# A change to a kernel

A Trainium2 kernel in Tile. Each change is traced through the code before it is run; then its result is given, and at the end why.

## The inputs

From the reference program:

~~~python
D_MODEL = 2048
BATCH = 1
SEQ = 256
DEPTH = 2
CHUNK = 64
Q_BLOCK = 128
N_MIXERS = 2
CONV_WIDTH = 31
N_HEADS = 16
QK_NOPE_DIM = 128
QK_ROPE_DIM = 64
V_HEAD_DIM = 128
Q_LORA_RANK = 512
KV_LORA_RANK = 512
D_FF = 4 * D_MODEL
ROPE_THETA = 10000.0
NORM_EPS = 1e-6
LN_EPS = 1e-5
N_CONV_LAYERS = (DEPTH + 1) // 2
N_MLA_LAYERS = DEPTH // 2
kernel_name = "hybrid_conformer_conv_mla_sqrelu_trunk"
_drawn_inputs = setup_inputs
def setup_inputs(seed: int = 0) -> dict:
    key = jax.random.key(seed)
    ks = iter(jax.random.split(key, 32))
    f32 = jnp.float32
    def dense(shape, fan_in):
        return jax.random.normal(next(ks), shape, f32) * (fan_in ** -0.5)
    def gain(shape):
        return 1.0 + 0.02 * jax.random.normal(next(ks), shape, f32)
    def bias(shape):
        return 0.02 * jax.random.normal(next(ks), shape, f32)
    Nc, Nm, D = N_CONV_LAYERS, N_MLA_LAYERS, D_MODEL
    x = jax.random.normal(next(ks), (BATCH, SEQ, D), f32)
    positions = jnp.broadcast_to(jnp.arange(SEQ, dtype=jnp.int32)[None, :], (BATCH, SEQ))
    return {
        "x": x,
        "positions": positions,
        "norm_mixer_g": gain((DEPTH, D)),
        "norm_mlp_g": gain((DEPTH, D)),
        "conv_w_pw1": dense((Nc, D, 2 * D), D),
        "conv_b_pw1": bias((Nc, 2 * D)),
        "conv_w_dw": dense((Nc, CONV_WIDTH, D), CONV_WIDTH),
        "conv_b_dw": bias((Nc, D)),
        "conv_ln_g": gain((Nc, D)),
        "conv_ln_b": bias((Nc, D)),
        "conv_w_pw2": dense((Nc, D, D), D),
        "conv_b_pw2": bias((Nc, D)),
        "mla_w_in": dense((Nm, D, Q_LORA_RANK + KV_LORA_RANK + QK_ROPE_DIM), D),
        "mla_q_norm_g": gain((Nm, Q_LORA_RANK)),
        "mla_kv_norm_g": gain((Nm, KV_LORA_RANK)),
        "mla_w_q_up": dense((Nm, Q_LORA_RANK, N_HEADS * (QK_NOPE_DIM + QK_ROPE_DIM)), Q_LORA_RANK),
        "mla_w_kv_up": dense((Nm, KV_LORA_RANK, N_HEADS * (QK_NOPE_DIM + V_HEAD_DIM)), KV_LORA_RANK),
        "mla_w_o": dense((Nm, N_HEADS * V_HEAD_DIM, D), N_HEADS * V_HEAD_DIM),
        "mlp_w1": dense((DEPTH, D, D_FF), D),
        "mlp_w2": dense((DEPTH, D_FF, D), D_FF),
        "final_norm_g": gain((D,)),
    }
def setup_inputs(seed=0):
    import zlib
    import numpy as np
    out = dict(_drawn_inputs(seed))
    spreads = {}
    factors = {'norm_mixer_g': 4.019,
     'conv_b_pw1': 4.105,
     'conv_ln_g': 3.94,
     'conv_ln_b': 4.626,
     'conv_b_pw2': 2.671,
     'mla_q_norm_g': 8.0,
     'mla_kv_norm_g': 8.0,
     'final_norm_g': 2.905}
    for name, (base, spread) in spreads.items():
        noise = np.random.default_rng([zlib.crc32(name.encode()), seed]).standard_normal(out[name].shape)
        drawn = base * np.exp(spread * noise) if base else spread * noise
        out[name] = __import__('jax').numpy.asarray(drawn.astype(out[name].dtype))
    for name, factor in factors.items():
        out[name] = (out[name] * factor).astype(out[name].dtype)
    return out
~~~

## The kernel

This version passes the check below. Parts that the changes do not touch are left out, as marked.

~~~python
import math
from contextlib import ExitStack
from fractions import Fraction
import concourse.bass as bass
import concourse.tile as tile
from concourse import mybir
from concourse._compat import with_exitstack
from concourse.masks import make_identity
F32 = mybir.dt.float32
F32R = mybir.dt.float32r
BF16 = mybir.dt.bfloat16
I32 = mybir.dt.int32
AF = mybir.ActivationFunctionType
ALU = mybir.AluOpType
AX = mybir.AxisListType
P = 128
D = 2048
KC = D // P
T = 2
S = T * P
FF = 4 * D
NB = 512
NNB = D // NB
W = 31
PAD = W - 1
H = 16
DN = 128
DR = 64
DV = 128
QR = 512
KR = 512
CHUNK = 64
HALVES = 2
PAD_CONST = 24
PAD_SMALL = 32
PAD_RIGHT = 48
PAD_KV = 8
PAD_O = 56
WB = 6
LOOK = WB // 2 - 1
PE_TAPS = (3, 3, 3, 3)
PE_MORE = (3, 16)
LEAD = 4
REST = (16, 12)
N_WARM = 14
N_WARM_LN = (8, 26, 14)
EPS = 1e-6
LN_EPS = 1e-5
SCALE = (DN + DR) ** -0.5
NEG = -1.0e30
TWO_PI = 2.0 * math.pi
def two_pi_parts(n, bits=6):
    rest = Fraction("6.283185307179586476925286766559005768394338798750")
    parts, lsb = [], Fraction(1, 8)
    for _ in range(n):
        q = (rest // lsb) * lsb
        parts.append(float(q))
        rest -= q
        lsb /= 1 << bits
    return parts
PI_PARTS = two_pi_parts(9)
# ... lines 62 to 88 left out
):
    nc = tc.nc
    PSUM = bass.MemoryType.PSUM
    const = ctx.enter_context(tc.tile_pool(name="const", bufs=1))
    main = ctx.enter_context(tc.tile_pool(name="main", bufs=1))
    wpool = ctx.enter_context(tc.tile_pool(name="wpool", bufs=2))
    small = ctx.enter_context(tc.tile_pool(name="small", bufs=2))
    psum, psum_cx = {}, [ExitStack()]
    def repool(name, **banks):
        psum_cx[0].close()
        psum_cx[0] = ExitStack()
        for kind, n in banks.items():
            psum[kind] = psum_cx[0].enter_context(tc.tile_pool(name=kind + name, bufs=n, space=PSUM, reuse_waits="tile"))
    ctx.callback(lambda: psum_cx[0].close())
    const.tile([P, PAD_CONST], F32, name="pad_const")
    small.tile([P, PAD_SMALL], F32, tag="pad_small", name="pad_small", bufs=1)
    edge = ctx.enter_context(tc.tile_pool(name="edge", bufs=1, side="right"))
    pad_right = edge.tile([P, PAD_RIGHT], F32, name="pad_right")
    nc.gpsimd.memset(pad_right, 0.0)
    uid = [0]
    def nm(s):
        uid[0] += 1
        return f"{s}_{uid[0]}"
    def acc_tile():
        return psum["acc"].tile([P, NB], F32, tag="acc", name=nm("acc"))
    def tr_tile():
        return psum["tr"].tile([P, NB], F32, tag="tr", name=nm("tr"))
    def load(srcs, nj):
        raw = wpool.tile([P, nj, sum(src.shape[-1] for src in srcs)], F32, tag="raw", name=nm("raw"), bufs=3)
        at = 0
        for src in srcs:
            nc.sync.dma_start(raw[:, :, at : at + src.shape[-1]], src)
            at += src.shape[-1]
        return raw
    def split_half(raw, h, eng):
        _, nj, cols = raw.shape
        js = slice(h * nj // 2, (h + 1) * nj // 2)
        hi = wpool.tile([P, nj // 2, cols], F32R, tag="hi", name=nm("hi"), bufs=WB)
        lo = wpool.tile([P, nj // 2, cols], F32R, tag="lo", name=nm("lo"), bufs=WB)
        nc.scalar.activation(hi, raw[:, js, :], AF.Copy)
        eng.tensor_tensor(lo, raw[:, js, :], hi.bitcast(F32), op=ALU.subtract)
        return hi, lo
    def split(raw, eng):
        half = raw.shape[1] // 2
        parts = [split_half(raw, h, eng) for h in range(2)]
        def at_j(j):
            hi, lo = parts[j // half]
            return hi[:, j % half, :], lo[:, j % half, :]
        return at_j
    def load_split(srcs, nj):
        return split(load(srcs, nj), nc.vector)
    def rows(w, k0, nk, c0, n):
        return w[k0 * P : (k0 + nk) * P, c0 : c0 + n].rearrange(
            "(j p) n -> p j n", p=P
        )
    def mm3(ps, sh, sl, mh, ml, start, stop):
        nc.tensor.matmul(ps, sh, mh, start=start, stop=False)
        nc.tensor.matmul(ps, sl, mh, start=False, stop=False)
        nc.tensor.matmul(ps, sh, ml, start=False, stop=stop)
    def hi_part(ps, hi, scale=1.0):
        nc.scalar.activation(hi, ps, AF.Copy, scale=scale)
    def lo_part(ps, hi, lo, scale=None):
        if scale is None:
            nc.vector.tensor_tensor(lo, ps, hi.bitcast(F32), op=ALU.subtract)
        else:
            nc.vector.scalar_tensor_tensor(
                out=lo, in0=ps, scalar=scale, in1=hi.bitcast(F32), op0=ALU.mult, op1=ALU.subtract
            )
    def rsqrt(ms, n, eps, name):
        v = small.tile([P, n], F32, tag=f"v{name}", name=nm("v"))
        y = small.tile([P, n], F32, tag=f"y{name}", name=nm("y"))
        t = small.tile([P, n], F32, tag=f"t{name}", name=nm("t"))
        nc.vector.tensor_scalar(v, ms, scalar1=eps, scalar2=None, op0=ALU.add)
        nc.scalar.activation(t, v, AF.Sqrt)
        nc.vector.reciprocal(y, t)
        nc.vector.tensor_tensor(t, y, y, op=ALU.mult)
        nc.vector.tensor_tensor(t, t, v, op=ALU.mult)
        nc.vector.tensor_scalar(t, t, scalar1=-0.5, scalar2=1.5, op0=ALU.mult, op1=ALU.add)
        nc.vector.tensor_tensor(y, y, t, op=ALU.mult)
        return y
    def warm(fn):
        w = small.tile([P, 1], F32, tag="warm", name=nm("warm"))
        nc.scalar.activation(w, ident[:, 0:1], fn)
    def keep_warm(src, n):
        pt = acc_tile()
        for i in range(n):
            nc.tensor.transpose(pt[:, i % 4 * P : (i % 4 + 1) * P], src, ident)
    def rms_rstd(ssq, n_parts, dim, name):
        ms = small.tile([P, T], F32, tag=f"ms{name}", name=nm("ms"))
        if n_parts > 1:
            nc.vector.tensor_reduce(ms, ssq, axis=AX.X, op=ALU.add)
            nc.vector.tensor_scalar(ms, ms, scalar1=1.0 / dim, scalar2=None, op0=ALU.mult)
        else:
            nc.vector.tensor_scalar(ms, ssq[:, :, 0], scalar1=1.0 / dim, scalar2=None, op0=ALU.mult)
        return rsqrt(ms, T, EPS, name)
    def to_T(src, k0, hi, lo, gain, pt=None):
        pt = pt if pt is not None else tr_tile()
        for j in range(2):
            for t in range(T):
                nc.tensor.transpose(
                    pt[:, j * S + t * P : j * S + (t + 1) * P],
                    src[:, t, (k0 + j) * P : (k0 + j + 1) * P],
                    ident,
                )
        ps = [pt[:, j * S : (j + 1) * S] for j in range(2)]
        for j in range(2):
            hi_part(ps[j], hi(k0 + j), gain[:, k0 + j : k0 + j + 1])
        for j in range(2):
            lo_part(ps[j], hi(k0 + j), lo(k0 + j), gain[:, k0 + j : k0 + j + 1])
    repool("c", acc=4, tr=2, sum=2)
    xs = main.tile([P, T, D], F32, name="xs")
# ... lines 200 to 207 left out
    ident = const.tile([P, P], F32, name="ident")
    make_identity(nc, ident)
    def stage_rows(pool, srcs, queue):
        stage = pool.tile([P, P], F32, tag="stage", name=nm("stage"), bufs=6)
        at = 0
        for v, r in srcs:
            queue.dma_start(stage[at : at + r, :], v.rearrange("a (c p) -> (a c) p", p=P))
            at += r
        return stage
    def turn(dst, stage):
        n = dst.shape[-1]
        pt = tr_tile()
        nc.tensor.transpose(pt[:, :n], stage[:n, :], ident[:n, :n])
        nc.vector.tensor_copy(dst, pt[:, :n])
    n_vecs, n_vecs2 = (sum(r for _, r in v) for v in (vec_rows, vec_rows2))
    vecs = const.tile([P, n_vecs], F32, name="vecs")
    vecs2 = const.tile([P, n_vecs2], F32, name="vecs2")
# ... lines 225 to 229 left out
    def right_pool(name, bufs):
        xt_cx[0].close()
        xt_cx[0] = ExitStack()
        return xt_cx[0].enter_context(tc.tile_pool(name=name, bufs=bufs, side="right", reuse_waits="tile"))
    ctx.callback(lambda: xt_cx[0].close())
    def open_xt(name):
        pool = right_pool(name, 1)
        xt[:] = [
            pool.tile([P, KC // NNB, 2 * S], F32R, name=nm("xt")) for _ in range(NNB)
        ]
# ... lines 240 to 243 left out
    scratch = main.tile([P, NB], F32, name="scratch")
    xh_kt = lambda k, t: xh(k)[:, t * P : (t + 1) * P]
    xl_kt = lambda k, t: xl(k)[:, t * P : (t + 1) * P]
    def residual_stage(last, gain, r_scale=None):
        ssq = small.tile([P, T, NNB], F32, tag="ssq", name=nm("ssq")) if last else None
        def add(n, ps, t):
            sl = slice(n * NB, (n + 1) * NB)
            if r_scale is None:
                nc.vector.tensor_tensor(xs[:, t, sl], ps[t], xs[:, t, sl], op=ALU.add)
            else:
                nc.vector.scalar_tensor_tensor(
                    out=xs[:, t, sl], in0=ps[t], scalar=r_scale[:, t : t + 1], in1=xs[:, t, sl],
                    op0=ALU.mult, op1=ALU.add,
                )
        def prepare(n, only=None):
            sl = slice(n * NB, (n + 1) * NB)
            if last:
                if gain is not None:
                    for j in range(2):
                        to_T(xs, 4 * n + 2 * j, xh, xl, gain)
                for t in range(T) if only is None else [only]:
                    nc.scalar.activation(scratch, xs[:, t, sl], AF.Square, accum_out=ssq[:, t, n : n + 1])
        return ssq, add, prepare
    def product_A(w, k_lo, nk, hi, lo, add, prepare, blocks=range(NNB), due=(), finish=None, before=None):
        due = list(due)
        for n in blocks:
            ps = [acc_tile() for _ in range(T)]
            n_end = 3 if finish is not None and n == blocks[-1] else 0
            wjs = []
            def products(u, t):
                for j in range(4):
                    k = 4 * u + j
                    mm3(ps[t], hi(k, t), lo(k, t), *wjs[u](j), k == 0, k == nk - 1)
            for u in range(nk // 4):
                wjs.append(load_split([rows(w, k_lo + 4 * u, 4, n * NB, NB)], 4))
                if u < nk // 4 - n_end:
                    for j in range(4):
                        k = 4 * u + j
                        for t in range(T):
                            mm3(ps[t], hi(k, t), lo(k, t), *wjs[u](j), k == 0, k == nk - 1)
                while due:
                    prepare(due.pop(0))
                if u == 0 and n_end:
                    before()
            if n_end:
                for t in range(T):
# ... lines 290 to 293 left out
                    finish(t)
            else:
                for t in range(T):
                    add(n, ps, t)
                due.append(n)
        while due:
            prepare(due.pop(0))
    def mlp(layer, ssq, next_gain, finish=None, before=None):
        with ExitStack() as cx:
            mp = cx.enter_context(tc.tile_pool(name=f"mp{layer}", bufs=1, reuse_waits="tile"))
            nkh = FF // P // HALVES
            r2 = small.tile([P, T], F32, tag="r2", name=nm("r2"))
            nssq = None
            for hf in range(HALVES):
                hh, hl = [], []
                for g in range(nkh // 4):
                    ps = [acc_tile() for _ in range(4)]
# ... lines 311 to 320 left out
                    gh = mp.tile([P, 4, S], F32R, tag="gh", name=nm("gh"), bufs=nkh // 4)
                    gl = mp.tile([P, 4, S], F32R, tag="gl", name=nm("gl"), bufs=nkh // 4)
                    for b2 in range(2):
                        v = mp.tile([P, 2, S], F32, tag="v", name=nm("v"), bufs=2)
                        for b in range(2):
                            o = ps[2 * b2 + b]
                            nc.scalar.activation(v[:, b, :], o[:, S:], AF.Copy)
                            nc.vector.tensor_tensor(v[:, b, :], o[:, :S], v[:, b, :], op=ALU.add)
                        nc.vector.scalar_tensor_tensor(out=v, in0=v, scalar=0.0, in1=v, op0=ALU.max, op1=ALU.mult)
                        bs = slice(2 * b2, 2 * b2 + 2)
                        nc.scalar.activation(gh[:, bs, :], v, AF.Copy)
                        nc.vector.tensor_tensor(gl[:, bs, :], v, gh[:, bs, :].bitcast(F32), op=ALU.subtract)
                    hh.append(gh)
                    hl.append(gl)
                if hf == 0:
                    r = rms_rstd(ssq, NNB, D, "n")
                    nc.vector.tensor_tensor(r2, r, r, op=ALU.mult)
                nssq, add, prepare = residual_stage(hf == HALVES - 1, next_gain, r2)
                product_A(
                    mlp_w2[layer],
                    hf * nkh,
                    nkh,
                    lambda k, t: hh[k // 4][:, k % 4, t * P : (t + 1) * P],
                    lambda k, t: hl[k // 4][:, k % 4, t * P : (t + 1) * P],
                    add,
                    prepare,
                    finish=(lambda t: finish(nssq, t)) if finish is not None and hf == HALVES - 1 else None,
                    before=lambda: before(nssq),
                )
            return nssq
    with ExitStack() as cx:
        cv = cx.enter_context(tc.tile_pool(name="cv", bufs=1, reuse_waits="tile"))
        cv2 = cx.enter_context(tc.tile_pool(name="cv2", bufs=2, reuse_waits="tile"))
# ... lines 354 to 357 left out
        NW = W * KC // 4
        w_dw = const.tile([P, W * KC], F32, name="w_dw")
        vecs_rows = stage_rows(cv, vec_rows, nc.scalar)
        xn = cv.tile([P, T, D], F32, tag="tok", name="xn")
        b2 = cv.tile([P, D], F32, name="b2")
        cn = cv.tile([P, T, D], F32, tag="tok", name="cn")
        sh = cv.tile([P, KC, S], F32R, name="sh")
        sl_ = cv.tile([P, KC, S], F32R, name="sl_")
        stats = cv.tile([P, T, KC // 2, 6], F32, name="stats")
        UC = 2
        NU = UC * KC
        raws, wjs = {}, {}
        def conv_load(n):
            if n < NU:
                c, k = n // UC, n % UC * 8
                raws[n] = load(
                    [rows(conv_w_pw1[0], k, 8, c * P, P), rows(conv_w_pw1[0], k, 8, D + c * P, P)], 8
                )
            elif n < NU + KC // 2:
                raws[n] = load([rows(conv_w_pw2[0], 2 * (n - NU), 2, 0, 2 * NB)], 2)
        def conv_half(n, h):
            if n < NU + KC // 2:
                wjs[n, h] = split_half(raws[n], h, nc.gpsimd if 0 < n + h and n < NU + 2 else nc.vector)
        def conv_split(n):
            conv_half(n, 0)
            conv_half(n, 1)
        def conv_w(n, j):
            half = raws[n].shape[1] // 2
            hi, lo = wjs[n, j // half]
            return hi[:, j % half, :], lo[:, j % half, :]
        def conv_mm(c, k0, nk=4):
            for k in range(k0, k0 + nk):
                wh, wl = conv_w(UC * c + k // 8, k % 8)
                for b in range(2):
                    bs = slice(b * P, (b + 1) * P)
                    o = pss[c][b][:, :S]
                    nc.tensor.matmul(o, wh[:, bs], xh(k), start=k == 0, stop=False)
                    nc.tensor.matmul(o, wh[:, bs], xl(k), start=False, stop=False)
                    nc.tensor.matmul(o, wl[:, bs], xh(k), start=False, stop=k == KC - 1)
        pss, ubs, pcs, cas, cts = {}, {}, {}, {}, {}
        n_pe = lambda c: 0 if c == 0 else PE_TAPS[c % 4] + {KC - 2: PE_MORE[0], KC - 1: PE_MORE[1]}.get(c, 0)
        rest = lambda c: {KC - 2: REST[1], KC - 1: 0}.get(c, REST[0])
        tap = lambda c, w: w_dw[:, w * KC + c : w * KC + c + 1]
        def sum_tile():
            return psum["sum"].tile([P, NB], F32, tag="sum", name=nm("sum"))
        def glu(c):
            ub = ubs[c] = cv2.tile([P, PAD + S], F32, tag="ub", name=nm("ub"), bufs=3)
            nc.gpsimd.memset(ub[:, 0:PAD], 0.0)
            sg = cv2.tile([P, S], F32, tag="sg", name=nm("sg"))
            va, ga = pss.pop(c)
            nc.scalar.activation(sg, ga[:, :S], AF.Sigmoid, bias=b_pw1[:, KC + c : KC + c + 1])
            nc.vector.scalar_tensor_tensor(
                out=ub[:, PAD:], in0=va[:, :S], scalar=b_pw1[:, c : c + 1], in1=sg, op0=ALU.add, op1=ALU.mult
            )
        def diag(c, w):
            dg = cv2.tile([P, P], F32, tag="dg", name=nm("dg"), bufs=16)
            nc.scalar.activation(dg, ident, AF.Copy, scale=tap(c, w))
            return dg
        def pe_taps(c, dgs):
            pc = pcs[c] = sum_tile()[:, :S]
            for w in range(n_pe(c)):
                if w == len(dgs):
                    dgs.append(diag(c, w))
                nc.tensor.matmul(pc, dgs[w], ubs[c][:, w : w + S], start=w == 0, stop=w == n_pe(c) - 1)
            left[c] = list(range(n_pe(c), W))
            if 0 < c < KC - 1:
                nc.scalar.activation(pc, pc, AF.Identity, bias=b_dw[:, c : c + 1])
            elif c:
                pcs[c], last_sum[:] = acc_tile()[:, :S], [pc]
        left, last_sum = {}, []
        def ca_part(c):
            if c // 2 not in cas:
                cas[c // 2] = cv2.tile([P, 2, S], F32, tag="ca", name=nm("ca"))
            return cas[c // 2][:, c % 2, :]
        def dve_tap(c):
            w = left[c].pop(0)
            out = pcs[c]
            if c in (0, KC - 1) and w == n_pe(c):
# ... lines 436 to 438 left out
                )
                return
            if c == KC - 1:
                if not left[c]:
                    half = cv2.tile([P, S], F32, tag="half", name=nm("half"), bufs=1)
# ... lines 444 to 446 left out
                    nc.vector.tensor_tensor(ca_part(c), last_sum[0], half, op=ALU.add)
                    return
            elif not left[c]:
                out = ca_part(c)
# ... lines 451 to 453 left out
        def dve_taps(c, rest, fill):
            n = 0
            while len(left[c]) > rest or left.get(c - 1):
                if left.get(c - 1):
                    dve_tap(c - 1)
                if n < LEAD and c < KC - 1 and left.get(c - 1):
                    if fill:
                        fill.pop(0)()
                elif len(left[c]) > rest:
                    dve_tap(c)
                n += 1
            while fill:
                fill.pop(0)()
        def to_tokens(c):
            if c % 2 == 0:
                cts[c // 2] = tr_tile()
            ct = cts[c // 2]
            for t in range(T):
                q = 2 * t + c % 2
                nc.tensor.transpose(
                    ct[:, q * P : (q + 1) * P], cas[c // 2][:, c % 2, t * P : (t + 1) * P], ident
                )
        def ln_stats(c):
            fill = []
            if c % 2 == 1:
                ct = cts.pop(c // 2)
                for t in range(T):
                    fill.append(
                        lambda t=t: nc.vector.bn_stats(stats[:, t, c // 2, :], ct[:, t * S : (t + 1) * S])
                    )
                fill.append(lambda: nc.scalar.activation(
                    cn[:, :, (c - 1) * P : (c + 1) * P], ct.rearrange("p (t n) -> p t n", t=T), AF.Copy
                ))
            return fill
        conv_load(0)
        conv_load(1)
        w_rows = []
        for i in range(4):
            w_rows.append(cv.tile([P, P], F32, tag="stage", name=nm("stage"), bufs=6))
# ... lines 493 to 497 left out
        with tc.manual_schedule():
            warm(AF.Sqrt)
            xst = cv.tile([P, NNB, 6], F32, name="xst")
            xsq = cv.tile([P, 2], F32, name="xsq")
            xmv = cv.tile([P, 2], F32, name="xmv")
            ms0 = cv.tile([P, T], F32, name="ms0")
            for h in range(2):
                hs = slice(h * D // 2, (h + 1) * D // 2)
                nc.scalar.activation(xn[:, 1, hs], xs[:, 1, hs], AF.Square, accum_out=xsq[:, h : h + 1])
            for n in range(NNB):
                nc.vector.bn_stats(xst[:, n, :], xs[:, 0, n * NB : (n + 1) * NB])
# ... lines 509 to 517 left out
            def norm0(n):
                for t in range(T):
                    nc.vector.tensor_scalar(
                        xn[:, t, n * NB : (n + 1) * NB], xs[:, t, n * NB : (n + 1) * NB],
                        scalar1=r0[:, t : t + 1], scalar2=None, op0=ALU.mult,
                    )
            def turn0(n):
                for j in range(2):
                    pt = acc_tile() if n == 2 else sum_tile() if n == 1 else None
                    to_T(xn, 4 * n + 2 * j, xh, xl, g_mix[0], pt)
            for n in range(NNB):
# ... lines 529 to 550 left out
            for c in range(1, KC + 1):
                n = UC * c
                conv_load(n + 3)
                glu(c - 1)
                fills += ln_stats(c - 4) if c > 3 else []
                fill, fills = fills[: 1 + c % 2], fills[1 + c % 2 :]
                if c < KC:
# ... lines 558 to 574 left out
                if 2 <= c < 2 + T * NNB:
                    t, i = divmod(c - 2, NNB)
                    sl = slice(i * NB, (i + 1) * NB)
                    nc.gpsimd.tensor_tensor(xs[:, t, sl], xs[:, t, sl], b2[:, sl], op=ALU.add)
            warm(AF.Sqrt)
            keep_warm(ident, N_WARM_LN[0])
# ... lines 581 to 587 left out
            mv = small.tile([P, T, 2], F32, tag="mv", name=nm("mv"))
# ... lines 589 to 594 left out
            def ln_norm(jj):
                ks = slice(2 * jj * P, (2 * jj + 2) * P)
                for t in range(T):
                    nc.vector.tensor_scalar(
                        cn[:, t, ks], cn[:, t, ks], scalar1=mv[:, t, 0:1], scalar2=rl[:, t : t + 1],
                        op0=ALU.subtract, op1=ALU.mult,
                    )
            def ln_swish(jj):
# ... lines 603 to 616 left out
                ks = slice(2 * jj, 2 * jj + 2)
                nc.scalar.activation(sh[:, ks, :], sp, AF.Copy)
                nc.vector.tensor_tensor(sl_[:, ks, :], sp, sh[:, ks, :].bitcast(F32), op=ALU.subtract)
            sh_kt = lambda k, t: sh[:, k, t * P : (t + 1) * P]
            sl_kt = lambda k, t: sl_[:, k, t * P : (t + 1) * P]
            NP = KC // 2
            for jj in range(3):
# ... lines 624 to 641 left out
        ssq, add, prepare = residual_stage(True, g_mlp[0])
# ... lines 643 to 646 left out
    HR = DR // 2
    with tc.tile_pool(name="rt", bufs=1, reuse_waits="tile") as rt:
        pos_i = rt.tile([P, T], I32, name="pos_i")
        nc.scalar.dma_start(pos_i, positions[0].rearrange("(t p) -> p t", p=P))
        pos = rt.tile([P, T], F32, name="pos")
        nc.vector.tensor_copy(pos, pos_i)
        fr = rt.tile([P, HR], F32, name="fr")
        nc.scalar.dma_start(fr, inv_freq[0:1, :].partition_broadcast(P))
        an = rt.tile([P, T, HR], F32, name="an")
        for t in range(T):
            nc.vector.tensor_scalar(an[:, t, :], fr, scalar1=pos[:, t : t + 1], scalar2=None, op0=ALU.mult)
        MAGIC = 1.5 * 2.0**23
        BIG = 2048.0
        k1 = rt.tile([P, T, HR], F32, name="k1")
        k2 = rt.tile([P, T, HR], F32, name="k2")
        an2 = rt.tile([P, T, HR], F32, name="an2")
        def turns(dst, src, unit):
            nc.vector.tensor_scalar(
                dst, src, scalar1=1.0 / (TWO_PI * unit), scalar2=MAGIC, op0=ALU.mult, op1=ALU.add
            )
            nc.vector.tensor_scalar(dst, dst, scalar1=MAGIC, scalar2=unit, op0=ALU.subtract, op1=ALU.mult)
        def off(dst, src, k, i):
            nc.vector.scalar_tensor_tensor(
                out=dst, in0=k, scalar=-PI_PARTS[i], in1=src, op0=ALU.mult, op1=ALU.add
            )
        turns(k1, an, BIG)
# ... lines 673 to 686 left out
        off(an, an, k2, 4)
        off(an, an, k1, 8)
        nc.vector.tensor_scalar(
            an, an, scalar1=3.1415925, scalar2=-3.1415925, op0=ALU.min, op1=ALU.max
        )
        sin = const.tile([P, T, HR], F32, name="sin")
        cos = const.tile([P, T, HR], F32, name="cos")
        nc.scalar.activation(sin, an, AF.Sin)
        nc.scalar.activation(an2, an, AF.Abs)
        nc.vector.tensor_scalar(an2, an2, scalar1=-1.0, scalar2=math.pi / 2, op0=ALU.mult, op1=ALU.add)
        nc.scalar.activation(cos, an2, AF.Sin)
    ssq = mlp(0, ssq, g_mix[1])
    with ExitStack() as cx:
        at = cx.enter_context(tc.tile_pool(name="at", bufs=1, reuse_waits="tile"))
        at2 = cx.enter_context(tc.tile_pool(name="at2", bufs=2, reuse_waits="tile"))
        def rope(dst, src, t, nh):
            a, b = src[:, :, 0:HR], src[:, :, HR:DR]
            cb = cos[:, t : t + 1, :].broadcast_to([P, nh, HR])
            sb = sin[:, t : t + 1, :].broadcast_to([P, nh, HR])
            m = [at2.tile([P, 4, HR], F32, tag=f"m{i}", name=nm("m"), bufs=1)[:, :nh, :] for i in range(4)]
            nc.vector.tensor_tensor(m[0], a, cb, op=ALU.mult)
            nc.vector.tensor_tensor(m[1], b, sb, op=ALU.mult)
            nc.vector.tensor_tensor(m[2], b, cb, op=ALU.mult)
            nc.vector.tensor_tensor(m[3], a, sb, op=ALU.mult)
            nc.vector.tensor_tensor(dst[:, :, 0:HR], m[0], m[1], op=ALU.subtract)
            nc.vector.tensor_tensor(dst[:, :, HR:DR], m[2], m[3], op=ALU.add)
        HG = 4
        NG = H // HG
        DQ = DN + DR
        NKV = (KR + DR) // 2
        NJ = 4
        wq4 = mla_w_q_up[0].rearrange("(j p) (h n) -> p j h n", p=P, n=DQ)
        units, pieces = [], {}
        def unit(key, srcs, shape):
            pieces[key] = len(units)
            units.append((srcs, shape))
        for u in range(KC // 2):
            unit(("kv", u), [rows(mla_w_in[0], 2 * u, 2, QR, 2 * NKV)], [P, 2, 2 * NKV])
        for u in range(KC // 4):
            unit(("q", u), [rows(mla_w_in[0], 4 * u, 4, 0, QR)], [P, 4, QR])
        def kv_unit(g, i):
            unit(("kvu", g, i), [rows(mla_w_kv_up[0], 0, NJ, (g * HG + 2 * i) * (DN + DV), 2 * (DN + DV))],
                 [P, NJ, 2 * (DN + DV)])
        def q_units(g):
            hs = slice(g * HG, (g + 1) * HG)
            unit(("qn", g), [wq4[:, j : j + 1, hs, :DN] for j in range(NJ)], [P, NJ, HG * DN])
            unit(("qp", g), [wq4[:, j : j + 1, hs, DN:] for j in range(NJ)], [P, NJ, HG * DR])
        for g in range(NG):
            if g == 0:
                kv_unit(g, 0)
                kv_unit(g, 1)
                q_units(g)
            else:
                q_units(g)
                kv_unit(g, 0)
                kv_unit(g, 1)
        for m in range(H // 2):
            unit(("o", m), [rows(mla_w_o[0], 2 * m, 2, 0, 2 * NB)], [P, 2, 2 * NB])
        raws, parts = {}, {}
        def u_load(n):
            if n < len(units):
                srcs, shape = units[n]
                raw = raws[n] = wpool.tile(shape, F32, tag="raw", name=nm("raw"), bufs=3)
                for i, src in enumerate(srcs):
                    dst = raw if len(srcs) == 1 else raw[:, i : i + 1, :]
                    if len(src.shape) == 4:
                        dst = dst.rearrange("p j (h n) -> p j h n", h=src.shape[2])
                    nc.sync.dma_start(dst, src)
        def u_split(n, h):
            if n < len(units):
                parts[n, h] = split_half(raws[n], h, nc.vector)
        def w_at(key, j):
            n = pieces[key]
            half = units[n][1][1] // 2
            hi, lo = parts[n, j // half]
            return hi[:, j % half, :], lo[:, j % half, :]
        def start_unit(key, h):
            n = pieces[key]
            pending.append((n + LOOK, h))
        pending = []
        def prefetch(n=9):
            while pending and n > 0:
                n -= 1
                u, h = pending.pop(0)
                u_split(u, h)
                if h == 1:
                    u_load(u + 3)
        pad_kv = at.tile([P, PAD_KV], F32, name="pad_kv")
        nc.gpsimd.memset(pad_kv, 0.0)
        kvh = at.tile([P, KR // P, S], F32R, name="kvh")
        kvl = at.tile([P, KR // P, S], F32R, name="kvl")
        qh = at.tile([P, QR // P, S], F32R, name="qh")
        ql = at.tile([P, QR // P, S], F32R, name="ql")
        kpA = at.tile([P, S], F32R, name="kpA")
        kpB = at.tile([P, S], F32R, name="kpB")
        qpB = [at.tile([P, HG, S], F32R, name=f"qpB{i}") for i in range(2)]
        mk, mq = scratch[:, :S], scratch[:, S:]
        for m in (mk, mq):
            nc.vector.memset(m[DR:, :], 0.0)
        for t in range(T):
            row = slice(DR + t * (P - DR) // 2, DR + t * (P - DR) // 2 + 1)
            nc.vector.memset(mk[row, (t + 1) * P - CHUNK : (t + 1) * P], NEG)
            nc.vector.memset(mq[row, t * P : t * P + CHUNK], 1.0)
        nc.scalar.activation(kpB[DR:, :], mk[DR:, :], AF.Copy)
        for i in range(2):
            for j in range(HG):
                nc.scalar.activation(qpB[i][DR:, j, :], mq[DR:, :], AF.Copy)
        pad_o = at.tile([P, PAD_O], F32, name="pad_o")
        nc.gpsimd.memset(pad_o, 0.0)
        oh = at.tile([P, H, S], F32R, name="oh")
        ol = at.tile([P, H, S], F32R, name="ol")
        kvh_k, kvl_k, qh_k, ql_k = (lambda k, a=a: a[:, k, :] for a in (kvh, kvl, qh, ql))
        def squares(src, dim):
            sq = small.tile([P, T, 1], F32, tag="sq", name=nm("sq"))
            for t in range(T):
                nc.scalar.activation(scratch, src[:, t, :dim], AF.Square, accum_out=sq[:, t, :])
            return sq
        def normed(src, dim, sq):
            rr = rms_rstd(sq, 1, dim, "m")
            for t in range(T):
                nc.vector.tensor_scalar(
                    src[:, t, :dim], src[:, t, :dim], scalar1=rr[:, t : t + 1], scalar2=None, op0=ALU.mult
                )
        gp = []
        kTs, vvs, qTs, qps, qpAs = {}, {}, {}, {}, {}
        def parts_tile(tag):
            return [gp[0].tile([P, HG, S], F32R, tag=tag + c, name=nm(tag + c)) for c in "hl"]
        def in_parts(o, parts, i):
            hi_part(o, parts[0][:, i, :])
            lo_part(o, parts[0][:, i, :], parts[1][:, i, :])
        def kv_piece(g, i, c):
            key = ("kvu", g, i)
            if i == 0 and c == 0:
                kTs[g] = parts_tile("kT")
                vvs[g] = gp[0].tile([P, T, HG * DV], F32, tag="vv", name=nm("vv"))
            if c < 2:
                start_unit(key, c)
            po = acc_tile()
            if c < 2:
                o = po[:, :S]
                ns = slice(c * (DN + DV), c * (DN + DV) + DN)
                for j in range(NJ):
                    wh, wl = w_at(key, j)
                    nc.tensor.matmul(o, wh[:, ns], kvh[:, j, :], start=j == 0, stop=False)
                    nc.tensor.matmul(o, wh[:, ns], kvl[:, j, :], start=False, stop=False)
                    nc.tensor.matmul(o, wl[:, ns], kvh[:, j, :], start=False, stop=j == NJ - 1)
                in_parts(o, kTs[g], 2 * i + c)
            else:
                t = c - 2
                ts = slice(t * P, (t + 1) * P)
                o = po[:, : 2 * DV].rearrange("p (h n) -> p h n", h=2)
                for j in range(NJ):
                    wh, wl = (a.rearrange("p (h n) -> p h n", h=2)[:, :, DN:] for a in w_at(key, j))
                    mm3(o, kvh[:, j, ts], kvl[:, j, ts], wh, wl, j == 0, j == NJ - 1)
                nc.vector.tensor_copy(vvs[g][:, t, 2 * i * DV : 2 * (i + 1) * DV], po[:, : 2 * DV])
        def qn_piece(g, i):
            key = ("qn", g)
            if i == 0:
                qTs[g] = parts_tile("qT")
            if i < 2:
                start_unit(key, i)
            o = acc_tile()[:, :S]
            ns = slice(i * DN, (i + 1) * DN)
            for j in range(NJ):
                wh, wl = w_at(key, j)
                nc.tensor.matmul(o, wh[:, ns], qh[:, j, :], start=j == 0, stop=False)
                nc.tensor.matmul(o, wh[:, ns], ql[:, j, :], start=False, stop=False)
                nc.tensor.matmul(o, wl[:, ns], qh[:, j, :], start=False, stop=j == NJ - 1)
            in_parts(o, qTs[g], i)
        def qp_piece(g, t):
            key = ("qp", g)
            start_unit(key, t)
            o = acc_tile()[:, : HG * DR]
            ts = slice(t * P, (t + 1) * P)
            for j in range(NJ):
                wh, wl = w_at(key, j)
                mm3(o, qh[:, j, ts], ql[:, j, ts], wh, wl, j == 0, j == NJ - 1)
            qp = at2.tile([P, HG, DR], F32, tag="qp", name=nm("qp"))
            rope(qp, o.rearrange("p (h n) -> p h n", h=HG), t, HG)
            hl = qps[g, t] = at2.tile([P, HG, 2, DR], F32R, tag="qhl", name=nm("qhl"))
            hi_part(qp, hl[:, :, 0, :])
            lo_part(qp, hl[:, :, 0, :], hl[:, :, 1, :])
        def qp_turn(g, m):
            pt = tr_tile()
            for i in range(2):
                for t in range(T):
                    nc.tensor.transpose(
                        pt[:, i * S + t * P : i * S + (t + 1) * P],
                        qps[g, t][:, 2 * m + i, :, :].rearrange("p a b -> p (a b)").bitcast(F32),
                        ident,
                    )
            if m == 0:
                qpAs[g] = gp[0].tile([P, HG, S], F32R, tag="qpA", name=nm("qpA"))
            hs = slice(2 * m, 2 * m + 2)
            o = pt.rearrange("p (i n) -> p i n", i=2)
            nc.scalar.activation(qpAs[g][:, hs, :], o, AF.Copy)
            nc.scalar.activation(qpB[g % 2][:DR, hs, :], o[:DR], AF.Copy)
        def kv_work(g):
            return [lambda i=i, c=c: kv_piece(g, i, c) for i in range(HG // 2) for c in range(4)]
        def q_work(g):
            return [lambda i=i: qn_piece(g, i) for i in range(HG)] + [lambda t=t: qp_piece(g, t) for t in range(T)]
        def group_work(g):
            kv = kv_work(g)
            return q_work(g) + kv
        sides = [(0, 0, P), (1, P, S)]
        scs, prs, zss, pTs = {}, {}, {}, {}
        def scores(h):
            g, i = divmod(h, HG)
            ss = scs[h] = acc_tile()
            mx = at2.tile([P, T], F32, tag="mx", name=nm("mx"))
            zs = zss[h] = at2.tile([P, T], F32, tag="zs", name=nm("zs"))
            pr = prs[h] = at2.tile([P, 3 * P], F32, tag="pr", name=nm("pr"))
            for t, at_, n in sides:
                o = ss[:, at_ : at_ + n]
                ts = slice(t * P, (t + 1) * P)
                qT, kT = ([a[:, i, :] for a in x] for x in (qTs[g], kTs[g]))
                mm3(o, qT[0][:, ts], qT[1][:, ts], kT[0][:, :n], kT[1][:, :n], True, False)
                nc.tensor.matmul(o, qpAs[g][:, i, ts], kpA[:, :n], start=False, stop=False)
                nc.tensor.matmul(o, qpB[g % 2][:, i, ts], kpB[:, :n], start=False, stop=True)
            for t, at_, n in sides:
                nc.vector.tensor_reduce(mx[:, t : t + 1], ss[:, at_ : at_ + n], axis=AX.X, op=ALU.max)
            nc.vector.tensor_scalar(mx, mx, scalar1=-SCALE, scalar2=None, op0=ALU.mult)
            for t, at_, n in sides:
                nc.scalar.activation(
                    pr[:, at_ : at_ + n], ss[:, at_ : at_ + n], AF.Exp, bias=mx[:, t : t + 1], scale=SCALE,
                    accum_out=zs[:, t : t + 1],
                )
        def weights(h):
            pr, zs = prs[h], zss.pop(h)
            nc.vector.reciprocal(zs, zs)
            for t, at_, n in sides:
                q = pr[:, at_ : at_ + n]
                nc.vector.tensor_scalar(q, q, scalar1=zs[:, t : t + 1], scalar2=None, op0=ALU.mult)
        def weights_turn(h):
            pr = prs.pop(h)
            pt = tr_tile()
            for b in range(3):
                nc.tensor.transpose(pt[:, b * P : (b + 1) * P], pr[:, b * P : (b + 1) * P], ident)
            pT = pTs[h] = gp[0].tile([P, 3 * P], F32, tag="pT", name=nm("pT"))
            nc.scalar.activation(pT, pt[:, : 3 * P], AF.Copy)
        def values(h):
            g, i = divmod(h, HG)
            pT = pTs.pop(h)
            vs = slice(i * DV, (i + 1) * DV)
            o = acc_tile()[:, :S]
            nc.tensor.matmul(o, vvs[g][:, 0, vs], pT[:, :S], start=True, stop=False)
            nc.tensor.matmul(o[:, P:], vvs[g][:, 1, vs], pT[:, S:], start=False, stop=True)
            hi_part(o, oh[:, h, :])
            lo_part(o, oh[:, h, :], ol[:, h, :])
        oh_kt = lambda k, t: oh[:, k, t * P : (t + 1) * P]
        ol_kt = lambda k, t: ol[:, k, t * P : (t + 1) * P]
        ps_o = []
        def o_piece(k):
            m, j = divmod(k, 2)
            if k == 0:
                ps_o.extend([[acc_tile() for _ in range(T)] for _ in range(2)])
            start_unit(("o", m), j)
            wh, wl = w_at(("o", m), j)
            for b in range(2):
                bs = slice(b * NB, (b + 1) * NB)
                for t in range(T):
                    mm3(ps_o[b][t], oh_kt(k, t), ol_kt(k, t), wh[:, bs], wl[:, bs], k == 0, k == H - 1)
        with tc.manual_schedule():
# ... lines 950 to 955 left out
            ckv = at.tile([P, T, KR + DR], F32, tag="cx", name="ckv")
# ... lines 957 to 968 left out
            for t in range(T):
                for i in range(2):
                    nc.scalar.activation(
                        ckv[:, t, i * NKV : (i + 1) * NKV], ps[t][i][:, :NKV], AF.Copy, scale=r[:, t : t + 1]
                    )
            ps = [acc_tile() for _ in range(T)]
            for k in range(KC):
                u, j = divmod(k, 4)
                if j in (0, 2):
                    start_unit(("q", u), j // 2)
                    prefetch()
                wh, wl = w_at(("q", u), j)
                for t in range(T):
                    mm3(ps[t], xh_kt(k, t), xl_kt(k, t), wh, wl, k == 0, k == KC - 1)
                if k == 0:
                    sq = squares(ckv, KR)
                if k == 3:
                    normed(ckv, KR, sq)
                    kps = []
                    for t in range(T):
                        kp = at2.tile([P, 1, DR], F32, tag="kp", name=nm("kp"))
                        rope(kp, ckv[:, t : t + 1, KR:], t, 1)
                        hhl = at2.tile([P, 3, DR], F32R, tag="hhl", name=nm("hhl"))
                        for i in range(2):
                            hi_part(kp[:, 0, :], hhl[:, i, :])
                        lo_part(kp[:, 0, :], hhl[:, 0, :], hhl[:, 2, :])
                        kps.append(hhl.rearrange("p a b -> p (a b)").bitcast(F32))
                if k == 9:
                    to_T(ckv, 0, kvh_k, kvl_k, g_kv)
                if k == 11:
                    to_T(ckv, 2, kvh_k, kvl_k, g_kv)
                if k == 13:
                    pt = tr_tile()
                    for t in range(T):
                        nc.tensor.transpose(pt[:, t * P : (t + 1) * P], kps[t][:, : 2 * DR], ident)
                        nc.tensor.transpose(pt[:DR, S + t * P : S + (t + 1) * P], kps[t][:, 2 * DR :], ident)
                    nc.scalar.activation(kpA, pt[:, :S], AF.Copy)
                    nc.scalar.activation(kpB[:DR, :], pt[:DR, S:], AF.Copy)
            cq = at.tile([P, T, QR], F32, tag="cx", name="cq")
            for t in range(T):
                nc.scalar.activation(cq[:, t, :], ps[t], AF.Copy, scale=r[:, t : t + 1])
            sq = squares(cq, QR)
            gp.append(right_pool("gp", 2))
            work = kv_work(0)
            for w in work[:2]:
                w()
                prefetch()
            normed(cq, QR, sq)
            for w in work[2:6]:
                w()
                prefetch()
            to_T(cq, 0, qh_k, ql_k, g_q)
            to_T(cq, 2, qh_k, ql_k, g_q)
            for w in work[6:] + q_work(0):
                w()
                prefetch()
            work = group_work(1)
            warm(AF.Exp)
            work[0]()
            for m in range(2):
                qp_turn(0, m)
            for w in work[1:3]:
                prefetch(1)
                w()
            work = work[3:]
            for g in range(NG):
                for i in range(HG):
                    h = g * HG + i
                    n = -(-len(work) // (HG - i))
                    todo, work = work[:n], work[n:]
                    scores(h)
                    todo.pop(0)()
                    if h > 0:
                        weights_turn(h - 1)
                    if i > 1 and g + 1 < NG:
                        qp_turn(g + 1, i - 2)
                    if h > 1:
                        values(h - 2)
                    weights(h)
                    prefetch(1)
                    for w in todo:
                        w()
                        prefetch(1)
                if g + 2 < NG:
                    work = group_work(g + 2)
                elif g + 2 == NG:
                    work = [lambda k=k: o_piece(k) for k in range(H - HG)]
            weights_turn(H - 1)
            values(H - 2)
            for k in (H - 4, H - 3):
                o_piece(k)
            values(H - 1)
            for k in (H - 2, H - 1):
                o_piece(k)
            prefetch()
        open_xt("xt1")
        ssq, add, prepare = residual_stage(True, g_mlp[1])
# ... lines 1066 to 1069 left out
    with tc.tile_pool(name="fin", bufs=1, reuse_waits="tile") as fp:
        gf = fp.tile([P, D], F32, name="gf")
        nc.scalar.dma_start(gf, final_norm_g.rearrange("(a n) -> a n", a=1).partition_broadcast(P))
        def gained(t, n):
            sl = slice(n * NB, (n + 1) * NB)
            nc.vector.tensor_tensor(xs[:, t, sl], xs[:, t, sl], gf[:, sl], op=ALU.mult)
        def finish(ssq, t):
            n = NNB - 1
            sl = slice(n * NB, (n + 1) * NB)
            v = small.tile([P, 1], F32, tag="msf", name=nm("ms"))
            w = small.tile([P, 1], F32, tag="wsf", name=nm("ws"))
            y = small.tile([P, 1], F32, tag="ysf", name=nm("ys"))
            q = small.tile([P, 1], F32, tag="qsf", name=nm("qs"))
# ... lines 1083 to 1088 left out
            for n in range(NNB):
# ... lines 1090 to 1094 left out
                elif n:
                    nc.scalar.activation(ob, ob, AF.Copy, scale=y)
                else:
                    nc.vector.tensor_scalar(ob, ob, scalar1=y, scalar2=None, op0=ALU.mult)
                nc.sync.dma_start(out[0, t * P : (t + 1) * P, n * NB : (n + 1) * NB], ob)
        part = []
        def before(ssq):
            for t in range(T):
                m = small.tile([P, 1], F32, tag="msp", name=nm("msp"))
                nc.vector.tensor_reduce(m, ssq[:, t, : NNB - 1], axis=AX.X, op=ALU.add)
                nc.vector.tensor_scalar(m, m, scalar1=1.0 / D, scalar2=EPS, op0=ALU.mult, op1=ALU.add)
                part.append(m)
                for n in range(NNB - 1):
                    gained(t, n)
        mlp(1, ssq, None, finish, before)
_INS = [
# ... lines 1111 to 1114 left out
def kernel(**inputs):
# ... lines 1116 to 1120 left out
    given = {name: np.ascontiguousarray(inputs[name]) for name in _INS}
    given["inv_freq"] = (10000.0 ** (-np.arange(0, DR, 2, dtype=np.float64) / DR)).astype(np.float32)[None, :]
    for name, a in given.items():
        arrays[f"in_{name}"] = a
        args.append(nc.dram_tensor(f"in_{name}", a.shape, mybir.dt.from_np(a.dtype), kind="ExternalInput").ap())
    args.append(nc.dram_tensor("out_0", (1, S, D), F32, kind="ExternalOutput").ap())
    with tile.TileContext(nc) as tc:
        trunk_kernel(tc, *args)
    r = run_bass_kernel_spmd(nc, [arrays], core_ids=[0])
    return r.results[0]["out_0"]
~~~

## The check

Each version is built for the chip and then run in the instruction-level simulator with its race detector on. The run must end, and the outputs must be finite and agree with the reference within bounds. A version can fail by a data race, a semaphore race, a deadlock, NaN or inf, wrong values, a read of memory that it has not written, or a refusal by the build. The simulator fills memory that was never written with NaN and refuses most reads of bytes that still belong to an earlier tile. Tile gives a tile its slot at its first write; tiles of one tag take their slots in the order in which the code first writes them, while other ready work may be reordered; a deadlock over slots is found when the kernel is built. The race detector takes semaphore waits and drains, with what follows from them, as order. Queue order serves between TensorE's matmuls and transposes, except in the row-tile case below; on another engine it does not order a compute instruction's write after an earlier compute instruction's read, whatever the distance. It also counts as data races, when nothing orders them, two engines on one PSUM bank and 32-partition quadrant, reads included; two matmuls from different row tiles of one tiling mode into one bank and quadrant; and two Pool instructions in which different Q7 cores both read or both write the same 16 partitions, the cores being counted from each operand's start partition. A wait on an engine's compute instruction covers its earlier compute instructions. Most reads of SBUF or PSUM bytes last written under another tensor's name are refused, padding included.

## Change 1, to the kernel above

~~~diff
--- before.py
+++ after.py
@@ -699,17 +699,17 @@
     with ExitStack() as cx:
         at = cx.enter_context(tc.tile_pool(name="at", bufs=1, reuse_waits="tile"))
         at2 = cx.enter_context(tc.tile_pool(name="at2", bufs=2, reuse_waits="tile"))
-        def rope(dst, src, t, nh):
+        def rope(dst, src, t, nh, eng):
             a, b = src[:, :, 0:HR], src[:, :, HR:DR]
             cb = cos[:, t : t + 1, :].broadcast_to([P, nh, HR])
             sb = sin[:, t : t + 1, :].broadcast_to([P, nh, HR])
             m = [at2.tile([P, 4, HR], F32, tag=f"m{i}", name=nm("m"), bufs=1)[:, :nh, :] for i in range(4)]
-            nc.vector.tensor_tensor(m[0], a, cb, op=ALU.mult)
-            nc.vector.tensor_tensor(m[1], b, sb, op=ALU.mult)
-            nc.vector.tensor_tensor(m[2], b, cb, op=ALU.mult)
-            nc.vector.tensor_tensor(m[3], a, sb, op=ALU.mult)
-            nc.vector.tensor_tensor(dst[:, :, 0:HR], m[0], m[1], op=ALU.subtract)
-            nc.vector.tensor_tensor(dst[:, :, HR:DR], m[2], m[3], op=ALU.add)
+            eng.tensor_tensor(m[0], a, cb, op=ALU.mult)
+            eng.tensor_tensor(m[1], b, sb, op=ALU.mult)
+            eng.tensor_tensor(m[2], b, cb, op=ALU.mult)
+            eng.tensor_tensor(m[3], a, sb, op=ALU.mult)
+            eng.tensor_tensor(dst[:, :, 0:HR], m[0], m[1], op=ALU.subtract)
+            eng.tensor_tensor(dst[:, :, HR:DR], m[2], m[3], op=ALU.add)
         HG = 4
         NG = H // HG
         DQ = DN + DR
@@ -729,8 +729,10 @@
                  [P, NJ, 2 * (DN + DV)])
         def q_units(g):
             hs = slice(g * HG, (g + 1) * HG)
-            unit(("qn", g), [wq4[:, j : j + 1, hs, :DN] for j in range(NJ)], [P, NJ, HG * DN])
-            unit(("qp", g), [wq4[:, j : j + 1, hs, DN:] for j in range(NJ)], [P, NJ, HG * DR])
+            qn = ("qn", g), [wq4[:, j : j + 1, hs, :DN] for j in range(NJ)], [P, NJ, HG * DN]
+            qp = ("qp", g), [wq4[:, j : j + 1, hs, DN:] for j in range(NJ)], [P, NJ, HG * DR]
+            for u in (qn, qp) if g else (qp, qn):
+                unit(*u)
         for g in range(NG):
             if g == 0:
                 kv_unit(g, 0)
@@ -861,11 +863,22 @@
             for j in range(NJ):
                 wh, wl = w_at(key, j)
                 mm3(o, qh[:, j, ts], ql[:, j, ts], wh, wl, j == 0, j == NJ - 1)
+            qr = at2.tile([P, HG, DR], F32, tag="qr", name=nm("qr"), bufs=1)
+            nc.scalar.activation(qr, o.rearrange("p (h n) -> p h n", h=HG), AF.Copy)
             qp = at2.tile([P, HG, DR], F32, tag="qp", name=nm("qp"))
-            rope(qp, o.rearrange("p (h n) -> p h n", h=HG), t, HG)
+            rope(qp, qr, t, HG, nc.gpsimd)
             hl = qps[g, t] = at2.tile([P, HG, 2, DR], F32R, tag="qhl", name=nm("qhl"))
+            later.append(lambda: qp_parts(qp, hl))
+        later = []
+        def piece(work):
+            due = list(later)
+            del later[:]
+            work()
+            for fn in due:
+                fn()
+        def qp_parts(qp, hl):
             hi_part(qp, hl[:, :, 0, :])
-            lo_part(qp, hl[:, :, 0, :], hl[:, :, 1, :])
+            nc.gpsimd.tensor_tensor(hl[:, :, 1, :], qp, hl[:, :, 0, :].bitcast(F32), op=ALU.subtract)
         def qp_turn(g, m):
             pt = tr_tile()
             for i in range(2):
@@ -884,7 +897,9 @@
         def kv_work(g):
             return [lambda i=i, c=c: kv_piece(g, i, c) for i in range(HG // 2) for c in range(4)]
         def q_work(g):
-            return [lambda i=i: qn_piece(g, i) for i in range(HG)] + [lambda t=t: qp_piece(g, t) for t in range(T)]
+            qn = [lambda i=i: qn_piece(g, i) for i in range(HG)]
+            qp = [lambda t=t: qp_piece(g, t) for t in range(T)]
+            return qn + qp if g else qp + qn
         def group_work(g):
             kv = kv_work(g)
             return q_work(g) + kv
@@ -986,8 +1001,8 @@
                     normed(ckv, KR, sq)
                     kps = []
                     for t in range(T):
-                        kp = at2.tile([P, 1, DR], F32, tag="kp", name=nm("kp"))
-                        rope(kp, ckv[:, t : t + 1, KR:], t, 1)
+                        kp = at2.tile([P, 1, DR], F32, tag="kp", name=nm("kp"), bufs=1)
+                        rope(kp, ckv[:, t : t + 1, KR:], t, 1, nc.vector)
                         hhl = at2.tile([P, 3, DR], F32R, tag="hhl", name=nm("hhl"))
                         for i in range(2):
                             hi_part(kp[:, 0, :], hhl[:, i, :])
@@ -1020,16 +1035,15 @@
             to_T(cq, 0, qh_k, ql_k, g_q)
             to_T(cq, 2, qh_k, ql_k, g_q)
             for w in work[6:] + q_work(0):
-                w()
+                piece(w)
                 prefetch()
             work = group_work(1)
             warm(AF.Exp)
-            work[0]()
             for m in range(2):
                 qp_turn(0, m)
-            for w in work[1:3]:
+            for w in work[:3]:
                 prefetch(1)
-                w()
+                piece(w)
             work = work[3:]
             for g in range(NG):
                 for i in range(HG):
@@ -1037,7 +1051,7 @@
                     n = -(-len(work) // (HG - i))
                     todo, work = work[:n], work[n:]
                     scores(h)
-                    todo.pop(0)()
+                    piece(todo.pop(0))
                     if h > 0:
                         weights_turn(h - 1)
                     if i > 1 and g + 1 < NG:
@@ -1047,7 +1061,7 @@
                     weights(h)
                     prefetch(1)
                     for w in todo:
-                        w()
+                        piece(w)
                         prefetch(1)
                 if g + 2 < NG:
                     work = group_work(g + 2)
~~~

### Trace

1. The diff, hunk by hunk:
 - `rope` takes `eng`. Its six `tensor_tensor` ops touch `src`, `m0`..`m3` (at2, bufs=1, [P,4,HR]), `cos`, `sin` and `dst`.
 - `q_units(g)` lists `("qp",0)` before `("qn",0)` for g = 0 only. This touches the numbering used by `raw`, `hi` and `lo`.
 - `qp_piece` adds `qr` (at2, [P,4,64] F32, bufs=1), filled by a ScalarE copy from the `acc` PSUM tile. `rope` runs on `nc.gpsimd`, and the hi/lo split is put in `later`.
 - `piece` and `qp_parts` are new. The lo part becomes a Pool `tensor_tensor`.
 - `q_work(0)` runs the qp pieces before the qn pieces.
 - `kp` goes from bufs=2 to bufs=1, and its rope stays on VectorE.
 - The call sites use `piece`, and `work[0]` of group 1 moves behind both `qp_turn(0, m)`.

2. Operand legality. Does any Pool op touch PSUM? The Trainium skill's PSUM page says GpSimd can neither read nor write it. `nc.scalar.activation(qr, o.rearrange(...), AF.Copy)` moves the product to SBUF first, and `rope(qp, qr, t, HG, nc.gpsimd)` reads `qr`, `cos`, `sin` and `m`, all from SBUF pools. `qp_parts` reads `qp` and `hl[:, :, 0, :].bitcast(F32)` and writes an F32R slice. The conv phase already uses Pool for an F32R subtract of the same form, through `split_half(..., nc.gpsimd ...)`. The broadcasts are a step of 0 or a dim of 32 elements along the free axis. Every operand starts at partition 0 and spans 128, so a Q7 core meets only its own 16 partitions in both of two Pool instructions. Legal.

3. Closures. `later.append(lambda: qp_parts(qp, hl))` captures the locals of one `qp_piece` call, and each call has its own scope, so there is no late-binding mix-up between t = 0 and t = 1. `later` is bound before the first call. `piece` copies the list, clears it, runs the work, then runs the copy; what the work appends waits for the next `piece`.

4. First trips, g = 0. The list is kv6, kv7, qp(0,0), qp(0,1), qn0, qn1, qn2, qn3.
 - piece(qp(0,0)): due is empty; matmuls, `qr`, six Pool ops.
 - piece(qp(0,1)): matmuls, `qr`, six Pool ops, then parts(0,0).
 - piece(qn0): matmuls, `in_parts`, then parts(0,1).
 
 Both `qhl` tiles are written before `qp_turn(0, 0)` reads `qps[0, t]`. Both halves, `[:, :, 0, :]` and `[:, :, 1, :]`, are filled, so the 128-column transpose input holds no unwritten byte.

5. Middle trips. After `work[:3]` (qn0..qn2 of group 1), 11 items remain. For i = 0, n = 3: qn3, qp(1,0), qp(1,1). parts(1,0) is issued inside the last of these. For i = 1, ceil(8/3) = 3: kv0 flushes parts(1,1). `qp_turn(1, 0)` comes at i = 2, after it. For group 2 there are 14 items: i = 0 takes 4 (qn0..3) and i = 1 takes 4 (qp0, qp1, kv0, kv1), so kv0 flushes parts(2,1) before i = 2. Group 3 has the same counts. At g = 3 the work is 12 `o_piece` calls and `later` is already empty. No turn reads an unwritten `qhl`.

6. Slots against the in-order queues under `manual_schedule`. Can the single `qr` slot close a cycle? The copy for (0,1) waits for the four Pool products of (0,0), which wait for the copy of (0,0), earlier on ScalarE, and for the earlier `kp` ropes. `qp` has two slots: (1,0) takes the slot of (0,0), whose readers in parts(0,0) were issued long before. `qhl` has two slots, taken at the first write in `qp_parts`: (1,0) needs (0,0) released, and its last reader `qp_turn(0, 1)` is issued before. (2,0) is written at g = 1, i = 1, after `qp_turn(1, 1)` at g = 0, i = 3. Pool's lo op waits for ScalarE's hi copy, issued just ahead of it, and that copy waits for an earlier Pool rope. Every wait points backwards in issue order, so there is no cycle.

7. `m0`..`m3` with bufs=1. Rope (0,1) on Pool overwrites what rope (0,0) read, a write after a read on one engine. The tiles are pool tiles of the same tags, and reuse is tracked with semaphores by the framework, as the VectorE form needed too. The first Pool rope follows VectorE's `kp` ropes across engines, which is another tracked reuse. No raw instruction steps outside that tracking.

8. `kp` with bufs=1. kp(1) is written by VectorE after two ScalarE `hi_part` reads and one VectorE `lo_part` of kp(0), all issued earlier. `kps` keeps `hhl` (2 slots), not `kp`, so nothing later reads kp(0).

9. Weight units. The order is kvu00, kvu01, qp0, qn0, qn1, qp1, ... and the consumption order matches. With `LOOK` = 2 and `WB` = 6, starting unit n half h splits unit n+2 half h into the slot of unit n-1 half h. For n = qn0 the victim is qp0; its reads end in qp(0,1), before qn0's `prefetch`. For n = qp0 the victim is kvu01, whose last reader is kv7, done before. For n = qn1 the victim is qn0, read until qn3, also before. `raw` for u+3 is loaded after the split of u, so 3 slots hold.

10. The moved `work[0]`. Previously its start was pending before the first `prefetch(1)`. Now the first `prefetch(1)` finds `pending` empty, since the preceding `prefetch()` drained it. Then qn0 starts half 0, `prefetch(1)` splits it, qn1 starts half 1, `prefetch(1)` splits it, qn2 runs. The split order is unchanged.

11. Space per partition at the `gp` peak, with small tiles rounded to 32 B:
 - const: 96 + 512 + 1984 + 512 + about 608 for vectors = 3712.
 - main: 16384 + 2048 = 18432.
 - wpool: 3·8192 + 12·4096 = 73728.
 - small: about 1280. edge: 192.
 - gp: 16384 + 8192 + 16384 + 8192 + 3072 = 52224.
 - at: 32 + 16384 + 2048 + 8192 + 224 + 32768 + 4608 = 64256.
 - at2 before: 2048 + 2048 + 4096 + 128 + 3072 + 512 + 1536 = 13440.
 
 The sum is about 227264. The change adds 1024 for `qr` and removes 256 for `kp`, giving about 228032. The skill's 208 KiB usable figure (212992) would already refuse the version that builds, so the bound here must lie above it, at most at the full 224 KiB (229376). At most about 1340 B stay free. Lines 200 to 207 and 240 to 243 could hold further allocations, so this is narrow rather than proved.

12. PSUM and values. `o` is now read by ScalarE alone, and its `acc` slot is released after that copy. Two matmul groups never share its bank. The F32 copy adds no reduced precision, the rope arithmetic is the same, and the hi/lo identity hi + lo = qp holds through `hl.bitcast(F32)`. DVE and Pool sharing a port costs only time.

13. Weighing. No certain fault appears. The riskiest new access is the deferred `qhl` write before `qp_turn`, closed by `for fn in due: fn()` in the next piece, always before the turn. The remaining doubt is the space margin, at most about 1.3 KiB. The forecast is a pass.

Verdict before the run: it passes the check (chance of passing: 85 in 100).

### Result

The version passed the check. It also gave the right result on a Trainium2 chip.

## Why change 1 passed

A near version deadlocked:

~~~text
DeadlockException: Deadlock detected!
Tile qp_1407_10022 (needed by I-10031, InstTensorTensor from kernel.py::711) is waiting for a slot of tag 'qp' of pool 'at2' (bufs=1); all of that tag's slots are held by qp_1397_9991.
Tile raw_1424_10084 (needed by I-10085, InstDMACopy from kernel.py::756) is waiting for a slot of tag 'raw' of pool 'wpool' (bufs=3); all of that tag's slots are held by raw_1377_9843, raw_1390_9928, raw_1415_10040.
If the tiles on a line above must be live at the same time, raise bufs= for their tag or give some of them another tag.
  line 1141, in kernel: with tile.TileContext(nc) as tc:
~~~

From that version to this one:

~~~diff
--- before.py
+++ after.py
@@ -866,5 +866,5 @@
             qr = at2.tile([P, HG, DR], F32, tag="qr", name=nm("qr"), bufs=1)
             nc.scalar.activation(qr, o.rearrange("p (h n) -> p h n", h=HG), AF.Copy)
-            qp = at2.tile([P, HG, DR], F32, tag="qp", name=nm("qp"), bufs=1)
+            qp = at2.tile([P, HG, DR], F32, tag="qp", name=nm("qp"))
             rope(qp, qr, t, HG, nc.gpsimd)
             hl = qps[g, t] = at2.tile([P, HG, 2, DR], F32R, tag="qhl", name=nm("qhl"))
@@ -1002,5 +1002,5 @@
                     kps = []
                     for t in range(T):
-                        kp = at2.tile([P, 1, DR], F32, tag="kp", name=nm("kp"))
+                        kp = at2.tile([P, 1, DR], F32, tag="kp", name=nm("kp"), bufs=1)
                         rope(kp, ckv[:, t : t + 1, KR:], t, 1, nc.vector)
                         hhl = at2.tile([P, 3, DR], F32R, tag="hhl", name=nm("hhl"))
~~~

The delicate place is the tag `qp`. `later.append(lambda: qp_parts(qp, hl))` puts off the readers of a `qp` tile, and `piece` calls `work()` before `for fn in due: fn()`. So in the piece for qp(0,1), the rope that writes the second `qp` tile comes ahead of qp_parts(0,0), the last readers of the first. Two `qp` tiles are live at once.

The line that holds is `qp = at2.tile([P, HG, DR], F32, tag="qp", name=nm("qp"))`, which takes the pool's `bufs=2`. The second rope gets the other slot, and the third tile, (1,0), comes after qp_parts(0,0).

The near version wrote `bufs=1` there. The message says that `qp_1407_10022`, needed by an `InstTensorTensor`, waits while `qp_1397_9991` holds the only slot. These are likely the t = 1 and t = 0 tiles of one group. The release needs `qp_parts`, which `tc.manual_schedule()` keeps behind the waiting rope. The `raw` line is likely the weight loads stalled behind it.

In the kernel before the change, `hi_part` and `lo_part` followed `rope` inside `qp_piece`, so no `qp` reader was put behind the next `qp` write.

The deciding rule, from the message and the code: under a manual schedule, when a tile's last reader is issued after the next tile's first write on the same engine, both tiles are live at once, and the tag needs as many slots as its tiles live at once.

The trace in hindsight. Steps 4 and 6 decided it: step 4 lists "six Pool ops, then parts(0,0)" for qp(0,1), and step 6 gives `qp` two slots. Step 6 tests the `qp` reuse only at (1,0), not the first overlap at (0,1), and step 13 names the `qhl` write as the riskiest access instead. The recounts: 14 pieces per group, 11 left after `work[:3]`, and 228032 bytes, 1344 short of 229376. That total rests partly on left-out lines and on an assumed limit of 224 KiB; the build settles that the kernel fits, not the exact margin.

To carry over. When a tile's readers are deferred past the next work item under a manual schedule, list the issue order of each tag's first writes and last readers, and check that `bufs` covers the tiles live at once, from the very first pair.
